# A change to a kernel

A Trainium2 kernel in raw Bass. Each change is traced through the code before it is run; then its result is given, and at the end why.

## The inputs

From the reference program:

~~~python
D_MODEL = 1024
BATCH = 1
SEQ = 256
DEPTH = 2
GRID_W = 64
CTX_LEN = 256
HEAD_DIM = 64
N_HEADS_A = 8
N_KV_A = 2
N_HEADS_B = 8
N_KV_B = 2
N_HEADS_N = 8
BRANCH_WIDTH = 8 * HEAD_DIM
N_BRANCHES = 3
Q_BLOCK = 128
WINDOW = 128
NA_ROWS = 8
NA_COLS = 16
ROPE_THETA = 10000.0
N_EXPERTS = 16
N_GROUPS = 4
EXPERTS_PER_GROUP = N_EXPERTS // N_GROUPS
TOP_K = 2
D_FF_EXPERT = 512
EPS = 1e-6
NEG_INF = -1e30
ATTN_SCALE = HEAD_DIM ** -0.5
IN_SPLITS = (N_HEADS_A * HEAD_DIM, N_KV_A * HEAD_DIM, N_KV_A * HEAD_DIM,
             N_HEADS_B * HEAD_DIM, N_KV_B * HEAD_DIM, N_KV_B * HEAD_DIM,
             N_HEADS_N * HEAD_DIM, N_HEADS_N * HEAD_DIM, N_HEADS_N * HEAD_DIM,
             N_BRANCHES * D_MODEL)
IN_COLS = sum(IN_SPLITS)
IN_OFFSETS = tuple(int(o) for o in np.cumsum(IN_SPLITS)[:-1])
kernel_name = 'hybrid_dit_parallel_attn_moe'
_drawn_inputs = setup_inputs
def setup_inputs(seed: int = 0) -> dict:
    key = jax.random.key(seed)
    ks = jax.random.split(key, 24)
    def nrm(k, shape, s):
        return jax.random.normal(k, shape, jnp.float32) * s
    return {
        'x': nrm(ks[0], (BATCH, SEQ, D_MODEL), 1.0),
        'c': nrm(ks[1], (BATCH, D_MODEL), 1.0),
        'ctx': nrm(ks[2], (BATCH, CTX_LEN, D_MODEL), 1.0),
        'c_ctx': nrm(ks[3], (D_MODEL,), 1.0),
        'w_mod': nrm(ks[4], (DEPTH, D_MODEL, 6 * D_MODEL), 0.5 * D_MODEL ** -0.5),
        'b_mod': nrm(ks[5], (DEPTH, 6 * D_MODEL), 0.02),
        'norm1': 1.0 + nrm(ks[6], (DEPTH, D_MODEL), 0.1),
        'norm2': 1.0 + nrm(ks[7], (DEPTH, D_MODEL), 0.1),
        'w_in': nrm(ks[8], (DEPTH, D_MODEL, IN_COLS), D_MODEL ** -0.5),
        'q_norm_a': 1.0 + nrm(ks[9], (DEPTH, HEAD_DIM), 0.1),
        'k_norm_a': 1.0 + nrm(ks[10], (DEPTH, HEAD_DIM), 0.1),
        'sink_b': nrm(ks[11], (DEPTH, N_HEADS_B), 1.0),
        'rpb_n': nrm(ks[12], (DEPTH, N_HEADS_N, 2 * NA_ROWS - 1, 2 * NA_COLS - 1), 0.5),
        'w_branch': nrm(ks[13], (DEPTH, N_BRANCHES, BRANCH_WIDTH, D_MODEL), BRANCH_WIDTH ** -0.5),
        'w_out': nrm(ks[14], (DEPTH, D_MODEL, D_MODEL), D_MODEL ** -0.5),
        'w_router': nrm(ks[15], (D_MODEL, N_EXPERTS), D_MODEL ** -0.5),
        'router_bias': nrm(ks[16], (N_EXPERTS,), 0.01),
        'w_e_gate': nrm(ks[17], (DEPTH, N_EXPERTS, D_MODEL, D_FF_EXPERT), D_MODEL ** -0.5),
        'w_e_up': nrm(ks[18], (DEPTH, N_EXPERTS, D_MODEL, D_FF_EXPERT), D_MODEL ** -0.5),
        'w_e_down': nrm(ks[19], (DEPTH, N_EXPERTS, D_FF_EXPERT, D_MODEL), D_FF_EXPERT ** -0.5),
        'final_norm': 1.0 + nrm(ks[20], (D_MODEL,), 0.1),
    }
def setup_inputs(seed=0):
    import zlib
    import numpy as np
    out = dict(_drawn_inputs(seed))
    spreads = {}
    factors = {'q_norm_a': 5.666, 'k_norm_a': 3.109, 'sink_b': 8.0}
    for name, (base, spread) in spreads.items():
        noise = np.random.default_rng([zlib.crc32(name.encode()), seed]).standard_normal(out[name].shape)
        drawn = base * np.exp(spread * noise) if base else spread * noise
        out[name] = jnp.asarray(drawn.astype(out[name].dtype))
    for name, factor in factors.items():
        out[name] = (out[name] * factor).astype(out[name].dtype)
    return out
~~~

## The kernel

This version passes the check below. Parts that the changes do not touch are left out, as marked.

~~~python
from contextlib import ExitStack
import concourse.bass as bass
from concourse import mybir
F32 = mybir.dt.float32
F16 = mybir.dt.float16
BF16 = mybir.dt.bfloat16
I32 = mybir.dt.int32
ALU = mybir.AluOpType
ACT = mybir.ActivationFunctionType
AX = mybir.AxisListType.X
P = 128
D = 1024
KD = D // P
L = 2
SEQ, CTX = 256, 256
NT = (SEQ + CTX) // P
NLAT = SEQ // P
DH = 64
H = 8
NB = 3
BW = H * DH
GRID_W = 64
CW = 512
NE = 16
NBIAS = 4
NPROB = 6
HALF = P // 2
HEAVY = (7, 2)
NG = 4
DFF = 512
CAP = P
PASS = NE * CAP
NMOD = 6 * D // CW
RING = (0, 1, 3, 4, 2, 5)
AHEAD = 3
H1_ROWS = (6, 7, 8, 9)
MOD_GAP = 8
MOD_BANK = (0, 1, 2, 3, 0, 1, 2, 3, 0, 1, 2, 3, 0, 4, 5, 0, 4, 5, 3, 4, 0, 1, 2, 3)
SLOTS = 6
UNIT = KD * CW
EPS = 1e-6
NEG = -1e30
A, B, N = range(NB)
Q_COL = (0, 768, 1536)
KV_COL = (512, 1280)
KN_COL, VN_COL, GATE_COL = 2048, 2560, 3072
T_IDENT = 0
T_ROPEC = T_IDENT + P
T_ROPES = T_ROPEC + NLAT * DH
T_IOTA = T_ROPES + NLAT * DH
T_RANK = T_IOTA + P
T_EBASE = T_RANK + NE
T_EPS = T_EBASE + NE
T_COLS = T_EPS + 1
M_BAND = 0
M_COLWIN = M_BAND + NLAT * CW
M_COLS = M_COLWIN + SEQ
H_PRE = 0
H_ONE = H_PRE + P
H_TOK = H_ONE + P
H_COLS = H_TOK + NT
def queries(l):
    return range(NT if l == 0 else NLAT)
def proj_units(l):
    nq = len(queries(l))
    return [("kvab", NT), ("qa", nq), ("qb", nq), ("kn", NT), ("vn", NT), ("qn", nq)]
def proj_jobs(l):
    return [(u, t) for u, n in proj_units(l) for t in range(n)]
def att_pairs(l):
    return [(b, t, j) for b in range(NB) for t in queries(l) for j in range(H // 2)]
def head(b, j, side):
    return 2 * j + side if b == N else 4 * side + j
NAT = [sum(sum(u != "vn" for u, _ in proj_jobs(x)) for x in range(l + 1)) for l in range(L)]
def biased(b, t):
    return b == B or (b == N and t < NLAT)
def merge_jobs(l):
    return [(n, half, t) for n in range(NB) for half in range(2) for t in queries(l)]
def before(jobs, l):
    return sum(len(jobs(x)) for x in range(l))
def full_rows(l, q):
    if q < 2:
        return True
    return q % 2 == 0 if l == 0 else q < 2 + HEAVY[l]
def first_row(l, q):
    return sum(CAP if full_rows(l, i) else HALF for i in range(q))
def fulls(n):
    return sum(full_rows(*divmod(i, NE)) for i in range(n))
def y_stores(l, q):
    return sum(1 if full_rows(*divmod(i, NE)) else 2 for i in range(NE * l + q + 1) if i % 2 == q % 2)
def stored_before(l, q):
    return y_stores(l, q) - (1 if full_rows(l, q) else 2)
def out_jobs(l):
    return [(t, half) for t in queries(l) for half in range(2)]
def plan_units():
# ... lines 95 to 97 left out
    def put(key, slot, dmas):
        order.append((key, slot, last[slot]))
        total[slot] += 16 * dmas
        landed[key] = (slot, total[slot])
        last[slot] = key
    for l in range(L):
        order = []
        names = [("mod", l, j) for j in range(MOD_GAP * l, NMOD)]
        names += [(u, l) for u, _ in proj_units(l)]
        names += [(x, l) for n in range(NB) for x in (f"wb{n}", f"g{n}0", f"g{n}1")] + [("wo0", l), ("wo1", l)]
        if l == 0:
            names += [("mod", 1, j) for j in range(MOD_GAP)]
        first = SLOTS - len(names) % SLOTS if l == 0 else 0
        for i, name in enumerate(names):
# ... lines 112 to 118 left out
def build(nc, t_in, out):
    x, c, ctx_in, c_ctx = t_in["x"], t_in["c"], t_in["ctx"], t_in["c_ctx"]
    sections, landed, held = plan_units()
    mod_d = nc.dram_tensor("mod_d", [L, 2, 6 * D], F32, kind="Internal").ap()
    hs_d = [nc.dram_tensor(f"hs_d{l}", [first_row(l, NE) + (NT - 1) * PASS, D], F32, kind="Internal").ap() for l in range(L)]
    h2_d = [nc.dram_tensor(f"h2_d{l}", [len(queries(l)) * P, D], F32, kind="Internal").ap() for l in range(L)]
    y_d = [nc.dram_tensor(f"y_d{l}", [first_row(l, NE) + (NT - 1) * PASS, D], F32, kind="Internal").ap() for l in range(L)]
    with ExitStack() as es:
        def sb(name, shape, dt=F32):
            return es.enter_context(nc.sbuf_tensor(name + "_sb", shape, dt))
        def sem(name):
            return es.enter_context(nc.semaphore(name))
        ring = sb("ring", [P, SLOTS, KD, CW])
        X = sb("X", [P, NT, D])
        HT = sb("HT", [P, KD, NT * P])
        QR = sb("QR", [P, NB * 4 * NT * P])
        KR = sb("KR", [P, 6 * D])
        MB = sb("MB", [P, 4 * D])
        WK = sb("WK", [P, 2 * D])
        tab = sb("tab", [P, T_COLS])
        tabh = sb("tabh", [P, H_COLS], F16)
        masks = sb("masks", [P, M_COLS], BF16)
        wr = sb("wr", [P, KD, NE])
        gq = sb("gq", [P, 2, DH])
        sink = sb("sink", [P, L, H])
        rbias = sb("rbias", [P, NE])
        ssq = sb("ssq", [P, NT])
        rms = sb("rms", [P, NT])
        rstd = sb("rstd", [P, NT])
        hss = sb("hss", [P, H])
        hrt = sb("hrt", [P, H])
        hrs = sb("hrs", [P, H])
        cT = sb("cT", [P, KD, 2])
        mx = sb("mx", [P, NPROB])
        mx2 = sb("mx2", [P, NPROB])
        nmx = sb("nmx", [P, NPROB])
        psm = sb("psm", [P, NPROB])
        rcp = sb("rcp", [P, NPROB])
        r_m = sb("r_m", [P, NT])
        r_n = sb("r_n", [P, NT])
        r_w = sb("r_w", [P, NT, 2])
        posm = sb("posm", [P, NT, NE])
        selh = sb("selh", [P, NT, NE], F16)
        slot_i = sb("slot_i", [P, 2, NT], I32)
        order = sb("order", [P, NE], I32)
        sp_idx = sb("sp_idx", [P, 1], I32)
        sp_pad = sb("sp_pad", [P, 1])
        cnt = sb("cnt", [P, 1])
        flag = sb("flag", [P, 1], I32)
        bank = [es.enter_context(nc.psum_tensor(f"bank{i}", [P, CW], F32)) for i in range(8)]
        ident = tab[:, T_IDENT:T_IDENT + P]
        WR = [ring[:, s] for s in range(SLOTS)]
        wdown = [ring[:, s].rearrange("p a b -> p (a b)").rearrange("p (k n) -> p k n", k=4) for s in range(SLOTS)]
        qT = [QR[:, b * 4 * NT * P:(b + 1) * 4 * NT * P].rearrange("p (j n) -> p j n", j=4) for b in range(NB)]
        kT = [KR[:, 0:512].rearrange("p (j n) -> p j n", j=1), KR[:, 512:1024].rearrange("p (j n) -> p j n", j=1),
              KR[:, 1024:3072].rearrange("p (j n) -> p j n", j=4)]
        vAB = KR[:, 3072:4096].rearrange("p (t b n) -> p t b n", t=NT, b=2)
        vN = KR[:, 4096:6144].rearrange("p (t n) -> p t n", t=NT)
        Y = KR[:, 0:4096].rearrange("p (t n) -> p t n", t=NT)
        gout = KR[:, 4096:6144].rearrange("p (s n) -> p s n", s=2)
        modb = MB[:, :].rearrange("p (s a n) -> p s a n", s=2, a=2)
        r_sc, r_sel, r_key, r_o1, r_o2, r_pos = (
            MB[:, NT * NE * i:NT * NE * (i + 1)].rearrange("p (t e) -> p t e", t=NT) for i in range(6))
        r_o12 = MB[:, NT * NE * 3:NT * NE * 5].rearrange("p (k t e) -> p k t e", k=2, t=NT)
        r_pair = MB[:, 512:512 + NT * NG * 6].rearrange("p (g k) -> p g k", k=6)
        r_g, r_gk = (MB[:, 640 + NT * NG * i:640 + NT * NG * (i + 1)].rearrange("p (t g) -> p t g", t=NT)
                     for i in range(2))
        r_num, r_base, r_light, r_move, r_row, r_rank = (MB[:, 1024 + NE * i:1040 + NE * i] for i in range(6))
        r_more = MB[:, 1280:1280 + NE * NE].rearrange("p (a b) -> p a b", a=NE)
        r_two = MB[:, 1536:1536 + 2 * NT * NE].rearrange("p (k t e) -> p k t e", k=2, t=NT)
        slotf = MB[:, 704:704 + 2 * NT].rearrange("p (k t) -> p k t", k=2)
        nat = [MB[:, 512 * i:512 * i + 512] for i in range(2)]
        hn_a, rope1, rope2, hsq = (MB[:, 512 * i:512 * i + 512] for i in range(2, 6))
        sbank = [bank[0], bank[1], bank[2], bank[7]]
        bias = [WK[:, SEQ * i:SEQ * i + SEQ] for i in range(NBIAS)]
        probs = [MB[:, 520 * i:520 * i + CW + 1] for i in range(NPROB)]
        hn = [WK[:, D * i:D * i + D] for i in range(2)]
        PT = [WK[:, 1024 + 512 * i:1536 + 512 * i].rearrange("p (k q) -> p k q", k=4) for i in range(2)]
        sg = [WK[:, 512 * i:512 * i + 512] for i in range(2)]
        wtmp = [WK[:, 1024 + 512 * i:1536 + 512 * i] for i in range(2)]
        junk = [[MB[:, D * t:D * t + D] for t in range(NT)],
                [WK[:, D * (t % 2):D * (t % 2) + D] for t in range(NT)],
                [QR[:, 4 * D:5 * D], QR[:, 5 * D:6 * D], KR[:, 0:D], KR[:, D:2 * D]]]
        bmod = [QR[0:2, CW * j:CW * j + CW] for j in range(NMOD)] +\
               [QR[0:2, 4 * D + CW * j:4 * D + CW * j + CW] for j in range(4)] +\
               [KR[0:2, CW * j:CW * j + CW] for j in range(4)] + [WK[0:2, CW * j:CW * j + CW] for j in range(4)]
        nrow = [[KR[0:2, 2 * D:3 * D], KR[0:2, 0:D]], [KR[0:2, 2 * D:3 * D]] * 2]
        mrow = [KR[0:2, c0:c0 + CW] for c0 in (3 * D, 3 * D + CW, D, D + CW)]
        crow = X[0:2, 3, :]
        h2n = [QR[:, D * t:D * t + D] for t in range(NT)]
        hg = [QR[:, D * i:D * i + D] for i in range(2)]
        hgT = [QR[:, 2 * D + D * i:3 * D + D * i].rearrange("p (k n) -> p k n", k=KD) for i in range(2)]
        esg = QR[:, 4096:4608]
        ea = QR[:, 4608:5120]
        eaT = QR[:, 5120:5632].rearrange("p (k n) -> p k n", k=4)
        yd = [KR[:, D * i:D * i + D] for i in range(2)]
        sp_oh = QR[:, 5632:5632 + NT * 64].bitcast(F16).rearrange("p (t n) -> p t n", t=NT)
        HTf = HT[:, :, :].rearrange("p a b -> p (a b)")
        ygat = [[W[:, D * (2 * i + k):D * (2 * i + k) + D] for k in range(2)] for W in (HTf, QR) for i in range(2)]
        w_in_slot = [sem(f"w_in_slot{s}") for s in range(SLOTS)]
        tab_in = sem("tab_in")
        const_in = sem("const_in")
        x_in = sem("x_in")
        c_in = sem("c_in")
        bmod_in = [sem(f"bmod_in{l}") for l in range(L)]
        gq_in = sem("gq_in")
        cT_mm = sem("cT_mm")
        cT_ready = sem("cT_ready")
        mod_mm = sem("mod_mm")
        mod_row = sem("mod_row")
        mod_store = [sem(f"mod_store{i}") for i in range(4)]
        modb_in = sem("modb_in")
        gout_in = sem("gout_in")
        sq_done = sem("sq_done")
        rms_done = sem("rms_done")
        dve_step = sem("dve_step")
        hn_ready = sem("hn_ready")
        h_tr = sem("h_tr")
        h_copied = sem("h_copied")
        h2_store = [sem(f"h2_store{i}") for i in range(2)]
        proj_mm = sem("proj_mm")
        hsq_done = sem("hsq_done")
        hms_done = sem("hms_done")
        hrt_done = sem("hrt_done")
        v_used = sem("v_used")
        nat_ready = sem("nat_ready")
        nat_tr = sem("nat_tr")
        nat_copied = sem("nat_copied")
        qk_mm = sem("qk_mm")
        bias_in = [sem(f"bias_in{i}") for i in range(NBIAS)]
        bias_ready = sem("bias_ready")
        nm_ready = sem("nm_ready")
        exp_done = sem("exp_done")
        p_norm = sem("p_norm")
        pt_tr = sem("pt_tr")
        pt_copied = sem("pt_copied")
        pv_mm = sem("pv_mm")
        o_copied = sem("o_copied")
        gate_mm = sem("gate_mm")
        branch_mm = sem("branch_mm")
        sig_ready = sem("sig_ready")
        merged = sem("merged")
        y_tr = sem("y_tr")
        y_copied = sem("y_copied")
        out_mm = sem("out_mm")
        x_att = sem("x_att")
        router_mm = sem("router_mm")
        score_ready = sem("score_ready")
        sel_ready = sem("sel_ready")
        pos_mm = sem("pos_mm")
        slot_ready = sem("slot_ready")
        order_ready = sem("order_ready")
        rows_put = sem("rows_put")
        rows_set = sem("rows_set")
        flag_ready = sem("flag_ready")
        hg_in = [sem(f"hg_in{i}") for i in range(2)]
        hg_tr = sem("hg_tr")
        hgT_copied = sem("hgT_copied")
        eg_mm = sem("eg_mm")
        eu_mm = sem("eu_mm")
# ... lines 279 to 292 left out
        def releases(key):
            if key[0] == "mod":
                return mod_mm, 2 * (NMOD * key[1] + key[2] + 1)
            if key[0] == "expert":
                _, l, s = key
# ... lines 298 to 315 left out
        def _(eng):
# ... lines 317 to 344 left out
            def expert_source(l, e, j):
                w = t_in[("w_e_gate", "w_e_up", "w_e_down")[j]]
                w = w[l, e] if isinstance(e, int) else w[l, bass.ds(e, 1)].rearrange("o k n -> (o k) n")
                return w.rearrange("(k p) n -> p k n", p=P)
            def load_expert(l, q, e, j):
                slot = 3 * (q % 2) + j
                if q < 2:
                    eng.wait_ge(*releases(held[l, slot][0]))
                else:
                    n = NE * l + q - 1
                    eng.wait_ge((eg_mm, eu_mm, ed_mm)[j], n * (2 if j == 2 else 1))
                dst = wdown[slot] if j == 2 else WR[slot]
                eng.dma_start(dst, expert_source(l, e, j)).then_inc(w_in_slot[slot], 16)
            def load_bias(l, n):
                t, h = divmod(n, H)
                for half in range(2):
                    r = 2 * t + half
                    dst = bias[n % NBIAS][GRID_W * half:GRID_W * half + GRID_W].rearrange("c (i k) -> c i k", i=4)
                    eng.dma_start(dst, t_in["rpb"][l, h, 7 - r:11 - r].rearrange("i c k -> c i k"))\
                        .then_inc(bias_in[n % NBIAS], 16)
            def load_biases(l):
                pairs = att_pairs(l)
                first = before(att_pairs, l) + pairs.index((N, 0, 0))
                eng.wait_ge(nat_copied, NAT[l])
                for n in range(NLAT * H):
                    if n >= NBIAS:
                        eng.wait_ge(nm_ready, 2 * first + n - NBIAS + 1)
                    load_bias(l, n)
            for l in range(L):
                for i, (key, slot, prev) in enumerate(sections[l]):
                    if prev == ("wb0", l):
                        load_biases(l)
                    if l == 0 and i == 1:
                        eng.wait_ge(c_in, 32)
                        eng.wait_ge(tab_in, 16)
                    if l == 0 and AHEAD <= i < NMOD:
                        eng.wait_ge(mod_mm, 2 * (i - AHEAD + 1))
                    if key == ("qa", 1):
                        for t in range(NT):
                            eng.wait_ge(ygat_in[t], 32)
                    load(key, slot, prev)
                for q, j in ((0, 0), (0, 1), (1, 0), (1, 1), (0, 2)):
                    load_expert(l, q, q, j)
                eng.wait_ge(order_ready, l + 1)
                here = 1
                for q in range(2, NE):
                    e = eng.value_load(order[0:1, q:q + 1], min_val=0, max_val=NE - 1)
                    load_expert(l, q, e, 0)
                    load_expert(l, q, e, 1)
                    load_expert(l, q - 1, here, 2)
                    here = e
                load_expert(l, NE - 1, here, 2)
                eng.wait_ge(flag_ready, l + 1)
                most = eng.value_load(flag[0:1, 0:1], min_val=0, max_val=NT * P)
                with eng.If(most > CAP):
                    q = sp[l]
                    for i in range(2):
                        eng.wait_ge(y_out[i], 16 * y_stores(l, NE - 2 + i))
                    with eng.Fori(0, NT - 1) as r:
                        with eng.Fori(0, NE) as e:
                            n = r * NE + e
                            eng.wait_ge(q["onehot"], n + 1)
                            for j in range(3):
                                dst = wdown[2] if j == 2 else WR[j]
                                eng.dma_start(dst, expert_source(l, e, j)).then_inc(q["w_in"], 16)
                    eng.wait_ge(q["w_in"], 48 * NE * (NT - 1))
                    eng.wait_ge(q["stored"], 16 * NE * (NT - 1))
        @block.gpsimd
        def _(eng):
            dma = eng.dma_start
            def load_bmod(l, dst, first):
                n = dst.shape[-1]
                dma(dst, t_in["b_mod"][l, CW * first:CW * first + n].unsqueeze(0).broadcast_to([2, n]))\
                    .then_inc(bmod_in[l], 16)
            def load_norm(l, i):
                dma(nrow[l][i], t_in[("norm1", "norm2")[i]][l].unsqueeze(0).broadcast_to([2, D]))\
                    .then_inc(bmod_in[l], 16)
            def store_mod(l, j):
                i = NMOD * l + j
                eng.wait_ge(mod_row, i + 1)
                dma(mod_d[l, :, CW * j:CW * j + CW], mrow[i % (2 if l else 4)]).then_inc(mod_store[i % 4], 16)
            def mod_stored(count):
                for i in range(4):
                    eng.wait_ge(mod_store[i], 4 * count)
            def load_modb(l, first):
                for s in range(2):
                    for a, part in ((0, first + 1), (1, first)):
                        dma(modb[:, s, a], mod_d[l, s, part * D:(part + 1) * D].unsqueeze(0).broadcast_to([P, D]))\
                            .then_inc(modb_in, 16)
            load_bmod(0, QR[0:2, 0:6 * D], 0)
            load_norm(0, 0)
            load_norm(0, 1)
            for j in range(NMOD):
                store_mod(0, j)
                if j == 3:
                    mod_stored(4)
                    eng.wait_ge(sq_done, NT)
                    load_modb(0, 0)
            dma(masks[:, :], t_in["masks"]).then_inc(const_in, 16)
            dma(tabh[:, :], t_in["tabh"]).then_inc(const_in, 16)
            dma(sink[:, :, :], t_in["sink_b"].unsqueeze(0).broadcast_to([P, L, H])).then_inc(const_in, 16)
            dma(rbias[:, :], t_in["router_bias"].unsqueeze(0).broadcast_to([P, NE])).then_inc(const_in, 16)
            dma(wr[:, :, :], t_in["w_router"].rearrange("(k p) e -> p k e", p=P)).then_inc(const_in, 16)
            def load_gout(l, part):
                for s in range(2):
                    dma(gout[:, s], mod_d[l, s, part * D:(part + 1) * D].unsqueeze(0).broadcast_to([P, D]))\
                        .then_inc(gout_in, 16)
            for l in range(L):
                nq = len(queries(l))
                M0, M = before(att_pairs, l), len(att_pairs(l))
                for i, name in enumerate(("q_norm_a", "k_norm_a")):
                    dma(gq[:, i], t_in[name][l].unsqueeze(0).broadcast_to([P, DH])).then_inc(gq_in, 16)
                if l == 0:
                    eng.wait_ge(const_in, 80)
                eng.wait_ge(nat_copied, NAT[l])
                some = t_in["x"][:, 0:HALF].broadcast_to([first_row(l, NE) // HALF, HALF, D])
                dma(hs_d[l][0:first_row(l, NE)].rearrange("(c p) d -> c p d", p=HALF), some).then_inc(rows_set, 16)
                for n in range(NLAT * H):
                    i = n % NBIAS
                    eng.wait_ge(bias_in[i], 32 * ((l * NLAT * H + n) // NBIAS + 1))
                    eng.tensor_tensor(bias[i], bias[i], masks[:, M_COLWIN:M_COLWIN + SEQ],
                                      ALU.add).then_inc(bias_ready, 1)
                eng.wait_ge(pv_mm, M0 + M)
                mod_stored(NMOD * (l + 1))
                load_gout(l, 2)
                load_modb(l, 3)
                if l == 0:
                    eng.wait_ge(y_tr, nq)
                    load_bmod(1, QR[0:2, 4 * D:6 * D], 0)
                    load_bmod(1, KR[0:2, 0:2 * D], 4)
                    load_norm(1, 0)
                for t in range(nq):
                    eng.wait_ge(hn_ready, NT * (2 * l + 1) + t + 1)
                    dma(h2_d[l][P * t:P * t + P], h2n[t]).then_inc(h2_store[t % 2], 16)
                eng.wait_ge(x_att, before(out_jobs, l) + 2 * nq)
                load_gout(l, 5)
                if l == 0:
                    store_mod(1, 0)
                for i in range(2):
                    eng.wait_ge(h2_store[i], 8 * (NT * l + nq))
                eng.wait_ge(rows_set, 16 * (l + 1))
                eng.wait_ge(slot_ready, l + 1)
                for t in range(nq):
                    for k in range(2):
                        eng.indirect_dma_start(hs_d[l], bass.IndirectOffsetOnAxis(ap=slot_i[:, k, t:t + 1], axis=0),
                                               h2n[t], None).then_inc(rows_put, 16)
                eng.wait_ge(rows_put, 32 * (NT * l + nq))
                def load_rows(q):
                    n = NE * l + q
                    rows = CAP if full_rows(l, q) else HALF
                    if n >= 2:
                        eng.wait_ge(hg_tr, n - 1)
                    dma(hg[q % 2][0:rows], hs_d[l][first_row(l, q):first_row(l, q) + rows]).then_inc(hg_in[q % 2], 16)
                load_rows(0)
                load_rows(1)
                if l == 0:
                    for j in range(1, 5):
                        store_mod(1, j)
                    load_norm(1, 1)
                    for j in range(5, MOD_GAP):
                        store_mod(1, j)
                    eng.wait_ge(flag_ready, 1)
                    load_bmod(1, WK[0:2, 0:2 * D], MOD_GAP)
                    load_modb(1, 0)
                for q in range(NE):
                    if q + 2 < NE:
                        load_rows(q + 2)
                    n = NE * l + q
                    eng.wait_ge(yd_lo, n + 1)
                    eng.wait_ge(yd_hi, fulls(n + 1))
                    if full_rows(l, q):
                        dma(y_d[l][first_row(l, q):first_row(l, q) + CAP], yd[q % 2]).then_inc(y_out[q % 2], 16)
                    else:
                        for half in range(2):
                            rows = slice(first_row(l, q), first_row(l, q) + HALF)
                            dma(y_d[l][rows, CW * half:CW * half + CW],
                                yd[q % 2][HALF * half:HALF * half + HALF, 0:CW]).then_inc(y_out[q % 2], 16)
                for i in range(2):
                    eng.wait_ge(y_out[i], 16 * y_stores(l, NE - 2 + i))
                def gather_outputs(table):
                    for t in range(nq):
                        for k in range(2):
                            eng.indirect_dma_start(ygat[t][k], None, table,
                                                   bass.IndirectOffsetOnAxis(ap=slot_i[:, k, t:t + 1], axis=0))\
                                .then_inc(ygat_in[t], 16)
                eng.wait_ge(flag_ready, l + 1)
                most = eng.value_load(flag[0:1, 0:1], min_val=0, max_val=NT * P)
                with eng.If(most > CAP):
                    q = sp[l]
                    with eng.Fori(0, NT - 1) as r:
                        with eng.Fori(0, NE) as e:
                            n = r * NE + e
                            eng.wait_ge(q["idx"], n + 1)
                            eng.tensor_tensor(sp_pad[:, :], rbias[:, 0:1], rbias[:, 0:1], ALU.add).then_inc(q["pad"], 1)
                            eng.indirect_dma_start(hg[0], None, h2_d[l],
                                                   bass.IndirectOffsetOnAxis(ap=sp_idx[:, 0:1], axis=0))\
                                .then_inc(q["rows_in"], 16)
                            eng.wait_ge(q["pad"], n + 1)
                            eng.wait_ge(q["y"], n + 1)
                            row = r * PASS + e * CAP + first_row(l, NE)
                            dma(y_d[l][bass.ds(row, CAP)], yd[0]).then_inc(q["stored"], 16)
                            eng.wait_ge(q["stored"], 16 * (n + 1))
                    gather_outputs(y_d[l])
                with eng.If(most <= CAP):
                    gather_outputs(y_d[l][0:first_row(l, NE)])
                if l == 0:
                    for j in range(MOD_GAP, NMOD):
                        store_mod(1, j)
            dma(modb[:, 0, 0], t_in["final_norm"].unsqueeze(0).broadcast_to([P, D])).then_inc(const_in, 16)
            for t in range(NLAT):
                eng.wait_ge(hn_ready, NT * 3 + NLAT + t + 1)
                dma(out[0, P * t:P * t + P], hn[t % 2]).then_inc(out_store, 16)
            eng.wait_ge(out_store, 16 * NLAT)
        @block.scalar
        def _(eng):
            act = eng.activation
            eng.dma_start(crow[0:1], c).then_inc(c_in, 16)
            eng.dma_start(crow[1:2], c_ctx.unsqueeze(0)).then_inc(c_in, 16)
            eng.dma_start(tab[:, :], t_in["tab"]).then_inc(tab_in, 16)
            eng.wait_ge(cT_mm, 1)
            act(cT[:, :, :].rearrange("p k s -> p (k s)"), bank[7][:, 0:2 * KD], ACT.Silu).then_inc(cT_ready, 1)
            for t in range(NLAT):
                eng.dma_start(X[:, t], x[0, P * t:P * t + P]).then_inc(x_in, 16)
            for t in range(NLAT):
                eng.dma_start(X[:, NLAT + t], ctx_in[0, P * t:P * t + P]).then_inc(x_in, 16)
            n_norm = 0
            def norm_root(t, squares):
                nonlocal n_norm
                act(squares[t], X[:, t], ACT.Square, accum_out=ssq[:, t:t + 1]).then_inc(sq_done, 1)
                n_norm += 1
                eng.wait_ge(sq_done, n_norm)
                act(rms[:, t:t + 1], ssq[:, t:t + 1], ACT.Sqrt, bias=tab[:, T_EPS:T_EPS + 1], scale=1.0 / D)\
                    .then_inc(rms_done, 1)
            def copy_h(n, t):
                eng.wait_ge(h_tr, n + 1)
                for g in range(2):
                    src = bank[4 + 2 * (t % 2) + g][:, :].rearrange("p (k q) -> p k q", k=4)
                    act(HT[:, 4 * g:4 * g + 4, P * t:P * t + P], src, ACT.Copy).then_inc(h_copied, 1)
            n_sq = 0
            n_nat = 0
            n_v = 0
            for l in range(L):
# ... lines 587 to 598 left out
                for i in range(4):
                    eng.wait_ge(mod_store[i], 4 * NMOD * (l + 1))
                jobs = proj_jobs(l)
                late = []
                def copy_nat(u, t):
                    nonlocal n_nat
                    eng.wait_ge(nat_tr, n_nat + 1)
                    src = bank[4 + n_nat % 2][:, :].rearrange("p (j q) -> p j q", j=4)
                    cols = slice(P * t, P * t + P)
                    if u == "kvab":
                        dst = KR[:, 0:1024].rearrange("p (j n) -> p j n", j=2)[:, :, cols]
                        act(dst, src[:, 0:2], ACT.Copy).then_inc(nat_copied, 1)
                    else:
                        dst = kT[N] if u == "kn" else qT["abn".index(u[1])]
                        act(dst[:, :, cols], src, ACT.Copy).then_inc(nat_copied, 1)
                    n_nat += 1
# ... lines 615 to 683 left out
                for t in range(nq):
                    eng.wait_ge(y_tr, (NT * l) + t + 1)
                    for g in range(2):
                        src = bank[4 + 2 * (t % 2) + g][:, :].rearrange("p (k q) -> p k q", k=4)
                        act(HT[:, 4 * g:4 * g + 4, P * t:P * t + P], src, ACT.Copy).then_inc(y_copied, 1)
                for t in range(nq):
                    eng.wait_ge(x_att, before(out_jobs, l) + 2 * (t + 1))
# ... lines 691 to 694 left out
                eng.wait_ge(router_mm, l + 1)
                act(r_sc[:, 0:nq].rearrange("p t e -> p (t e)"), bank[3][:, 0:nq * NE], ACT.Sigmoid)\
                    .then_inc(score_ready, 1)
                def copy_hgT(q):
                    n = NE * l + q
                    eng.wait_ge(hg_tr, n + 1)
                    if n >= 2:
                        eng.wait_ge(eu_mm, n - 1)
                    if full_rows(l, q):
                        for g in range(2):
                            src = bank[6 + g][:, :].rearrange("p (k q) -> p k q", k=4)
                            act(hgT[q % 2][:, 4 * g:4 * g + 4], src, ACT.Copy).then_inc(hgT_copied, 1)
                    else:
                        src = bank[6][:, :].rearrange("p (k q) -> p k q", k=KD)
                        act(hgT[q % 2][:, :, 0:HALF], src, ACT.Copy).then_inc(hgT_copied, 1)
                def silu(q):
                    n = NE * l + q
                    eng.wait_ge(eg_mm, n + 1)
                    if n:
                        eng.wait_ge(ea_ready, n)
                    if full_rows(l, q):
                        act(esg, bank[0][:, :], ACT.Silu).then_inc(silu_done, 1)
                    else:
                        act(esg[0:HALF], bank[0][HALF:P, :], ACT.Silu).then_inc(silu_done, 1)
                def store_hi(q):
                    n = NE * l + q
                    if full_rows(l, q):
                        eng.wait_ge(ed_mm, 2 * n + 2)
                        if n >= 2:
                            eng.wait_ge(y_out[q % 2], 16 * stored_before(l, q))
                        act(yd[q % 2][:, CW:D], bank[5][:, :], ACT.Copy).then_inc(yd_hi, 1)
                copy_hgT(0)
                silu(0)
                copy_hgT(1)
                for q in range(1, NE):
                    silu(q)
                    if q + 1 < NE:
                        copy_hgT(q + 1)
                    store_hi(q - 1)
                store_hi(NE - 1)
                eng.wait_ge(flag_ready, l + 1)
                most = eng.value_load(flag[0:1, 0:1], min_val=0, max_val=NT * P)
                with eng.If(most > CAP):
                    q = sp[l]
                    for i in range(2):
                        eng.wait_ge(y_out[i], 16 * y_stores(l, NE - 2 + i))
                    with eng.Fori(0, (NT - 1) * NE) as n:
                        eng.wait_ge(q["hg_tr"], n + 1)
                        for g in range(2):
                            src = bank[6 + g][:, :].rearrange("p (k q) -> p k q", k=4)
                            act(hgT[0][:, 4 * g:4 * g + 4], src, ACT.Copy).then_inc(q["hgT"], 1)
                        eng.wait_ge(q["up_mm"], n + 1)
                        act(esg, bank[0][:, :], ACT.Silu).then_inc(q["silu"], 1)
            for t in range(NLAT):
                eng.wait_ge(x_moe, NT + t + 1)
                norm_root(t, junk[2])
        @block.vector
        def _(eng):
            tt, ts, stt = eng.tensor_tensor, eng.tensor_scalar, eng.scalar_tensor_tensor
            steps = [0]
            def link(ins):
                ins.then_inc(dve_step, 1)
                steps[0] += 1
                eng.wait_ge(dve_step, steps[0])
            def mod_rows(i):
                l, j = divmod(i, NMOD)
                if j == 0:
                    eng.wait_ge(bmod_in[l], 16 * 3)
                if i == NMOD + MOD_GAP:
                    eng.wait_ge(bmod_in[l], 16 * 5)
                eng.wait_ge(mod_mm, 2 * (i + 1))
                n = 2 if l else 4
                if i >= n:
                    eng.wait_ge(mod_store[(i - n) % 4], 16 * ((i - n) // 4 + 1))
                row, b = mrow[i % n], bmod[i]
                made = [bank[MOD_BANK[i]][HALF * side:HALF * side + 2, :] for side in range(2)]
                part, half = divmod(j, 2)
                link(tt(row, made[1], b, ALU.add))
                if part in (1, 4):
                    link(tt(row, row, made[0], ALU.add))
                    stt(row, row, 1.0, nrow[l][part // 4][:, CW * half:CW * half + CW], ALU.add, ALU.mult)\
                        .then_inc(mod_row, 1)
                else:
                    tt(row, row, made[0], ALU.add).then_inc(mod_row, 1)
            n_hn = 0
            n_norm = 0
            def inverse_root(t):
                nonlocal n_norm
                n_norm += 1
                eng.wait_ge(rms_done, n_norm)
                link(eng.reciprocal(rstd[:, t:t + 1], rms[:, t:t + 1]))
            def modulated(t, dst):
                nonlocal n_hn
                s = 0 if t < NLAT else 1
                inverse_root(t)
                if n_hn >= 2:
                    eng.wait_ge(h_tr, n_hn - 1)
                link(stt(dst, X[:, t], rstd[:, t:t + 1], modb[:, s, 0], ALU.mult, ALU.mult))
                tt(dst, dst, modb[:, s, 1], ALU.add).then_inc(hn_ready, 1)
                n_hn += 1
            n_hsq, n_nat = 0, 0
            for i in range(NMOD):
                mod_rows(i)
                if i in H1_ROWS:
                    t = H1_ROWS.index(i)
                    if t == 0:
                        eng.wait_ge(modb_in, 64)
                    modulated(t, hn[t % 2])
            eng.wait_ge(tab_in, 16)
            for l in range(L):
                nq = len(queries(l))
                eng.wait_ge(gq_in, 32 * (l + 1))
                def heads(v, k):
                    return v.rearrange("p (h d) -> p h d", h=k)
                def normed(pb, k, gain, scale_in_root):
                    nonlocal n_hsq
                    eng.wait_ge(hsq_done, n_hsq + 1)
                    link(eng.tensor_reduce(hss[:, 0:k], heads(hsq[:, 0:k * DH], k), AX, ALU.add))
                    if scale_in_root:
                        ts(hss[:, 0:k], hss[:, 0:k], DH * EPS, None, ALU.add).then_inc(hms_done, 1)
                    else:
                        ts(hss[:, 0:k], hss[:, 0:k], 1.0 / DH, EPS, ALU.mult, ALU.add).then_inc(hms_done, 1)
                    n_hsq += 1
                    eng.wait_ge(hrt_done, n_hsq)
                    link(eng.reciprocal(hrs[:, 0:k], hrt[:, 0:k]))
                    o = heads(hn_a[:, 0:k * DH], k)
                    link(tt(o, heads(pb, k), hrs[:, 0:k].unsqueeze(2).broadcast_to([P, k, DH]), ALU.mult))
                    return o, gq[:, gain].unsqueeze(1).broadcast_to([P, k, DH])
                def rotate(v, k, t, dst, view):
                    r1, r2 = rope1[:, 0:k * DH], rope2[:, 0:k * DH]
                    cos = tab[:, T_ROPEC + DH * t:T_ROPEC + DH * t + DH].unsqueeze(1).broadcast_to([P, k, DH])
                    tt(heads(r1, k), heads(v, k), cos, ALU.mult)
                    v5 = v.rearrange("p (h a x i) -> p h a x i", a=2, x=2, i=16)
                    o5 = r2.rearrange("p (h a x i) -> p h a x i", a=2, x=2, i=16)
                    for xx in range(2):
                        c0 = T_ROPES + DH * t + 32 * xx
                        sin = tab[:, c0:c0 + 32].rearrange("p (a i) -> p a i", a=2).unsqueeze(1)\
                            .broadcast_to([P, k, 2, 16])
                        ins = tt(o5[:, :, :, xx], v5[:, :, :, 1 - xx], sin, ALU.mult)
                    link(ins)
                    return tt(view(dst, False), view(r1, True), view(r2, True), ALU.add)
                def pair_view(v, source):
                    if source:
                        return v.rearrange("p (g j d) -> p g j d", g=2, j=4)
                    return v.rearrange("p (j g d) -> p g j d", g=2, j=4)
                def same_view(v, source):
                    return v
# ... lines 842 to 953 left out
                def bc(v, k):
                    return v.unsqueeze(2).broadcast_to([P, nq, k])
                R = [P, nq, NE]
# ... lines 957 to 974 left out
                def per_group(v):
                    return v.rearrange("p t g -> p (t g)").unsqueeze(2).broadcast_to([P, nq * NG, NG])
# ... lines 977 to 988 left out
                if l == 0:
                    mod_rows(NMOD)
                def per_expert(v):
                    return v.unsqueeze(1).broadcast_to(R)
# ... lines 993 to 1053 left out
                if l == 0:
                    for i in range(1, MOD_GAP):
                        mod_rows(NMOD + i)
                def gated(q):
                    n = NE * l + q
                    eng.wait_ge(silu_done, n + 1)
                    eng.wait_ge(eu_mm, n + 1)
                    if n:
                        eng.wait_ge(ea_tr, n)
                    if full_rows(l, q):
                        tt(ea, esg, bank[1][:, :], ALU.mult).then_inc(ea_ready, 1)
                    else:
                        tt(ea[0:HALF], esg[0:HALF], bank[0][0:HALF, :], ALU.mult).then_inc(ea_ready, 1)
                def store_lo(q):
                    n = NE * l + q
                    eng.wait_ge(ed_mm, 2 * n + (1 if full_rows(l, q) else 2))
                    if n >= 2:
                        eng.wait_ge(y_out[q % 2], 16 * stored_before(l, q))
                    eng.tensor_copy(yd[q % 2][:, 0:CW], bank[4][:, :]).then_inc(yd_lo, 1)
                def copy_eaT(q):
                    n = NE * l + q
                    rows = P if full_rows(l, q) else HALF
                    eng.wait_ge(ea_tr, n + 1)
                    eng.tensor_copy(eaT[:, :, 0:rows], bank[2][:, 0:4 * rows].rearrange("p (k q) -> p k q", k=4))\
                        .then_inc(eaT_copied, 1)
# ... lines 1079 to 1111 left out
                def add_experts(t):
                    eng.wait_ge(ygat_in[t], 32 * (l + 1))
                    y0, y1 = ygat[t]
                    link(ts(y0, y0, r_w[:, t, 0:1], None, ALU.mult))
                    link(stt(y0, y1, r_w[:, t, 1:2], y0, ALU.mult, ALU.add))
                    link(tt(y0, y0, gout[:, 0 if t < NLAT else 1], ALU.mult))
                    tt(X[:, t], X[:, t], y0, ALU.add).then_inc(x_moe, 1)
                    eng.wait_ge(x_moe, NT * l + t + 1)
                if l == 0:
                    for t in range(NT):
                        if t < 2:
                            mod_rows(NMOD + MOD_GAP + t)
                        add_experts(t)
                        if t == 1:
# ... lines 1126 to 1128 left out
                        if t == 1:
                            mod_rows(2 * NMOD - 2)
                            mod_rows(2 * NMOD - 1)
                    modulated(NT - 1, hn[(NT - 1) % 2])
                else:
# ... lines 1134 to 1140 left out
        def _(eng):
            mm = eng.matmul
            def arrived(key):
                slot, n = landed[key]
                eng.wait_ge(w_in_slot[slot], n)
                return slot
# ... lines 1147 to 1154 left out
            def transposes(src, dst, count):
                for k in range(count):
                    ins = mm(dst[:, P * k:P * k + P], src[:, P * k:P * k + P], ident,
                             start=True, stop=True, is_transpose=True)
                return ins
            def transpose_h(t, src=hn):
                nonlocal n_h
                eng.wait_ge(hn_ready, n_h + 1)
                if n_h >= 2 and t >= 2:
                    eng.wait_ge(h_copied, 2 * (n_h - 1))
                for g in range(2):
                    ins = transposes(src[t % len(src)][:, CW * g:CW * g + CW], bank[4 + 2 * (t % 2) + g], 4)
                ins.then_inc(h_tr, 1)
                n_h += 1
            def modulation(i):
                slot, use = arrived(("mod", *divmod(i, NMOD))), MOD_BANK[i]
                before_it = [k for k in range(i) if MOD_BANK[k] == use]
                if before_it:
                    eng.wait_ge(mod_row, before_it[-1] + 1)
                for k in range(KD // 2):
                    for side in range(2):
                        ins = mm(bank[use][HALF * side:HALF * side + 2, :], cT[:, KD // 2 * side + k, :],
                                 WR[slot][:, KD // 2 * side + k], start=(k == 0), stop=(k == KD // 2 - 1))
                        if k == KD // 2 - 1:
                            ins.then_inc(mod_mm, 1)
            for i in range(NMOD):
                modulation(i)
                if i - 2 in H1_ROWS:
                    transpose_h(H1_ROWS.index(i - 2))
            for t in range(NT):
                if H1_ROWS[t] + 2 >= NMOD:
                    transpose_h(t)
            n_nat, n_v, n_all_att = 0, 0, 0
            for l in range(L):
# ... lines 1189 to 1195 left out
                def transpose_nat(u):
                    nonlocal n_nat
                    eng.wait_ge(nat_ready, n_nat + 1)
                    if n_nat - n_nat0 >= 2:
                        eng.wait_ge(nat_copied, n_nat - 1)
                    transposes(nat[n_nat % 2], bank[4 + n_nat % 2], 2 if u == "kvab" else 4).then_inc(nat_tr, 1)
                    n_nat += 1
                for j, (u, t) in enumerate(jobs):
                    slot = arrived((u, l))
                    if j < NT:
# ... lines 1206 to 1210 left out
                        eng.wait_ge(h_copied, 2 * (NT * 2 * l + t + 1))
                        eng.wait_ge(mod_row, NMOD * (l + 1) - 3 + j)
                    if j >= 4:
                        past = jobs[:j - 3]
# ... lines 1215 to 1218 left out
                    for k in range(KD):
                        ins = mm(bank[j % 4][:, :], HT[:, k, P * t:P * t + P], WR[slot][:, k],
                                 start=(k == 0), stop=(k == KD - 1))
                    ins.then_inc(proj_mm, 1)
# ... lines 1223 to 1274 left out
                for i, (n, half, t) in enumerate(merge_jobs(l)):
# ... lines 1276 to 1279 left out
                    for k in range(KD):
                        ins = mm(bank[i % 2][:, :], HT[:, k, P * t:P * t + P], WR[wg][:, k],
                                 start=(k == 0), stop=(k == KD - 1))
                    ins.then_inc(gate_mm, 1)
# ... lines 1284 to 1294 left out
                def router(t):
                    eng.wait_ge(h_copied, 2 * (NT * (2 * l + 1) + t + 1))
                    for k in range(KD):
                        ins = mm(bank[3][:, NE * t:NE * t + NE], HT[:, k, P * t:P * t + P], wr[:, k],
                                 start=(k == 0), stop=(k == KD - 1))
                    return ins
                for i, (t, half) in enumerate(out_jobs(l)):
# ... lines 1302 to 1305 left out
                    for k in range(KD):
                        ins = mm(bank[i % 3][:, :], HT[:, k, P * t:P * t + P], WR[slot][:, k],
                                 start=(k == 0), stop=(k == KD - 1))
                    ins.then_inc(out_mm, 1)
# ... lines 1310 to 1319 left out
                if l == 0:
                    modulation(NMOD)
                eng.wait_ge(sel_ready, l + 1)
                ones = tabh[:, H_ONE:H_ONE + P]
# ... lines 1324 to 1330 left out
                if l == 0:
                    for i in range(1, MOD_GAP):
                        modulation(NMOD + i)
                base = {s: held[l, s][1] for s in range(SLOTS)}
                def copies(n):
                    return n + fulls(n)
                def rows_of(src, q, dst, count):
                    if full_rows(l, q):
                        return transposes(src, dst, count)
                    for k in range(count):
                        ins = mm(dst[:, HALF * k:HALF * k + HALF], src[0:HALF, P * k:P * k + P],
                                 ident[0:HALF, 0:HALF], start=True, stop=True, is_transpose=True)
                    return ins
                def transpose_rows(q):
                    n = NE * l + q
                    eng.wait_ge(hg_in[q % 2], 16 * (n // 2 + 1))
                    if n:
                        eng.wait_ge(hgT_copied, copies(n))
                    if full_rows(l, q):
                        for g in range(2):
                            ins = transposes(hg[q % 2][:, CW * g:CW * g + CW], bank[6 + g], 4)
                    else:
                        ins = rows_of(hg[q % 2], q, bank[6], KD)
                    ins.then_inc(hg_tr, 1)
                def weights(q, j):
                    slot = 3 * (q % 2) + j
                    eng.wait_ge(w_in_slot[slot], base[slot] + 16 * (q // 2 + 1))
                    return slot
# ... lines 1359 to 1406 left out
                def transpose_a(q):
                    n = NE * l + q
                    eng.wait_ge(ea_ready, n + 1)
                    if n:
                        eng.wait_ge(eaT_copied, n)
                    rows_of(ea, q, bank[2], 4).then_inc(ea_tr, 1)
# ... lines 1413 to 1454 left out
                if l == 0:
                    eng.wait_ge(eaT_copied, NE)
                    for j in range(MOD_GAP, NMOD):
                        modulation(NMOD + j)
def tables():
    import numpy as np
# ... lines 1461 to 1479 left out
    masks[:, M_COLWIN:M_COLWIN + SEQ] = np.tile(win, (1, 4))
# ... lines 1481 to 1489 left out
def kernel(**inputs):
# ... lines 1491 to 1499 left out
    t_in = {k: nc.dram_tensor(k, v.shape, mybir.dt.from_np(v.dtype), kind="ExternalInput").ap()
            for k, v in arrays.items()}
    out = nc.dram_tensor("out", (1, SEQ, D), F32, kind="ExternalOutput").ap()
    build(nc, t_in, out)
    return run(nc, [arrays], core_ids=[0]).results[0]["out"]
~~~

## The check

Each version is built for the chip and then run in the instruction-level simulator with its race detector on. The run must end, and the outputs must be finite and agree with the reference within bounds. A version can fail by a data race, a semaphore race, a deadlock, NaN or inf, wrong values, a read of memory that it has not written, or a refusal by the build. The simulator fills memory that was never written with NaN and refuses most reads of bytes that still belong to an earlier tile.

## Change 1, to the kernel above

~~~diff
--- before.py
+++ after.py
@@ -204,6 +204,7 @@
                [KR[0:2, CW * j:CW * j + CW] for j in range(4)] + [WK[0:2, CW * j:CW * j + CW] for j in range(4)]
         nrow = [[KR[0:2, 2 * D:3 * D], KR[0:2, 0:D]], [KR[0:2, 2 * D:3 * D]] * 2]
         mrow = [KR[0:2, c0:c0 + CW] for c0 in (3 * D, 3 * D + CW, D, D + CW)]
+        mrow1 = [HT[0:2, j, :] for j in range(MOD_GAP)] + [mrow[j % 2] for j in range(MOD_GAP, NMOD)]
         crow = X[0:2, 3, :]
         h2n = [QR[:, D * t:D * t + D] for t in range(NT)]
         hg = [QR[:, D * i:D * i + D] for i in range(2)]
@@ -422,7 +423,7 @@
             def store_mod(l, j):
                 i = NMOD * l + j
                 eng.wait_ge(mod_row, i + 1)
-                dma(mod_d[l, :, CW * j:CW * j + CW], mrow[i % (2 if l else 4)]).then_inc(mod_store[i % 4], 16)
+                dma(mod_d[l, :, CW * j:CW * j + CW], mrow1[j] if l else mrow[j % 4]).then_inc(mod_store[i % 4], 16)
             def mod_stored(count):
                 for i in range(4):
                     eng.wait_ge(mod_store[i], 4 * count)
@@ -505,10 +506,12 @@
                         store_mod(1, j)
                     eng.wait_ge(flag_ready, 1)
                     load_bmod(1, WK[0:2, 0:2 * D], MOD_GAP)
+                    mod_stored(NMOD + MOD_GAP)
                     load_modb(1, 0)
+                load_rows(2)
                 for q in range(NE):
-                    if q + 2 < NE:
-                        load_rows(q + 2)
+                    if q + 3 < NE:
+                        load_rows(q + 3)
                     n = NE * l + q
                     eng.wait_ge(yd_lo, n + 1)
                     eng.wait_ge(yd_hi, fulls(n + 1))
@@ -763,10 +766,10 @@
                 if i == NMOD + MOD_GAP:
                     eng.wait_ge(bmod_in[l], 16 * 5)
                 eng.wait_ge(mod_mm, 2 * (i + 1))
-                n = 2 if l else 4
-                if i >= n:
-                    eng.wait_ge(mod_store[(i - n) % 4], 16 * ((i - n) // 4 + 1))
-                row, b = mrow[i % n], bmod[i]
+                last_use = i - 4 if l == 0 else i - 2 if j >= MOD_GAP + 2 else -1
+                if last_use >= 0:
+                    eng.wait_ge(mod_store[last_use % 4], 16 * (last_use // 4 + 1))
+                row, b = mrow1[j] if l else mrow[j % 4], bmod[i]
                 made = [bank[MOD_BANK[i]][HALF * side:HALF * side + 2, :] for side in range(2)]
                 part, half = divmod(j, 2)
                 link(tt(row, made[1], b, ALU.add))
~~~

### Trace

1. The hunks, in the diff's order.
- Hunk 1 adds `mrow1`: `HT[0:2, j, :]` for j = 0..7, then `mrow[j % 2]` for j = 8..11.
- Hunk 2 makes `store_mod` read `mrow1[j]` in layer 1 and `mrow[j % 4]` in layer 0; semaphores `mod_row`, `mod_store[i % 4]`.
- Hunk 3 adds `mod_stored(NMOD + MOD_GAP)` before `load_modb(1, 0)`, adds `load_rows(2)` before the expert loop, and prefetches `load_rows(q + 3)`; touches `hg`, `hg_in`, `hg_tr`, `yd_lo`, `yd_hi`, `y_out`.
- Hunk 4 replaces the reuse wait in `mod_rows` by `last_use` and writes to `mrow1[j]` in layer 1.

2. Shapes. `NMOD` = 6·1024/512 = 12, `MOD_GAP` = 8, `KD` = 8. `HT` is [128, 8, 512], so `HT[0:2, j, :]` is [2, 512] fp32 in SBUF, matching `CW` and `mod_d[l, :, CW*j:CW*j+CW]`. It starts at partition 0, as do `bmod[i]` and `nrow`, so the SBUF inputs of `stt(row, row, 1.0, nrow…)` share a start partition. VectorE writes each row in `tt(row, made[1], b, ALU.add)` before the DMA reads it behind `mod_row`. No new allocation.

3. Layer 0 waits. i = 4 gives `last_use` 0, `mod_store[0] >= 16`; i = 11 gives 7, `mod_store[3] >= 32`. These equal the old values with n = 4.

4. Layer 1 waits. For j = 0..9 `last_use` is -1. For i = 22 it is 20: `mod_store[0] >= 96`; stores 0, 4, 8, 12, 16, 20 give 96. For i = 23 it is 21: `mod_store[1] >= 96`. j = 8 and 9 write `mrow[0]`, `mrow[1]`, last read by layer-0 stores 8 and 9. GpSimd passed `mod_stored(12)` before `load_modb(0, 3)`, and VectorE consumes that `modb`, so those reads are behind it.

5. `mod_stored(20)` waits each `mod_store[i] >= 80`. Stores 0..19 put five DMAs on each semaphore, 5·16 = 80, the full count issued at that point. All of `store_mod(1, 0..7)` precede it on GpSimd, so it can be met, and it orders the `mod_d` writes before `load_modb(1, 0)` reads them. This restores the order the removed VectorE waits used to supply.

6. Can two stores in flight on one `mod_store` semaphore fool a wait? Stores 12 and 16 now share `mod_store[0]` with no wait between them. The waits on it at intermediate values (64 for layer 1) are gone; the remaining ones are 48 (before store 12 is issued), 80 and 96. Each names the total issued up to then, so no partial sum meets it.

7. Does the write to `HT` meet the router's reads? `mod_rows(NMOD)` writes `HT[0:2, 0, :]` after `eng.wait_ge(mod_mm, 26)`. TensorE issues `modulation(NMOD)` after the `router(t)` matmuls that read `HT`. The Trainium skill, PSUM page, states that matmuls start and complete in program order, so the increment on the modulation matmul follows the router's reads, and the router itself waited on `h_copied` for ScalarE's writes. The exact place of the `router` calls is left out. Later `HT` is reused through `ygat` gathers, which GpSimd issues after `mod_stored(20)`; that line closes the stores' reads.

8. `load_rows` by hand, layer 0. `full_rows(0, q)` is true for q = 0, 1 and even q. `load_rows(2)` waits `hg_tr >= 1` and writes `hg[0]`, whose reader, transpose 0, has then finished. On trip q GpSimd first calls `load_rows(q + 3)`, waiting `hg_tr >= n - 1` with n = q + 3, that is `hg_tr >= q + 2`: `transpose_rows(q + 1)` must have completed. Only afterwards does it wait `yd_lo`, `yd_hi` and store y(q). Trip 0 needs transpose 1, trip 6 needs transpose 7, trip 12 (loading 15) needs transpose 13. Before the change the `load_rows(q + 2)` of trip q needed only transpose q.

9. Buffer and semaphore safety of the deeper prefetch. `hg[q % 2]` is overwritten only after transpose q-2. `hg_in[q % 2]` gets its next increment only after that transpose, which itself waited `16 * (n // 2 + 1)`, so one DMA is in flight per semaphore. Layer 1: `load_rows(0)` has n = 16 and waits `hg_tr >= 15`; `load_rows(2)` waits 17, transpose n = 16. The counts hold.

10. Does store y(q) now close a cycle? It depends on `transpose_rows(q + 1)`, which needs `hg_in` for q+1 (loaded on trip q-2) and `hgT_copied >= copies(q + 1)`, i.e. `copy_hgT(q)`. ScalarE order is `silu(q-1)`, `copy_hgT(q)`, `store_hi(q-2)`; before it stands `store_hi(q-3)`, which needs `y_out` of store q-5. That is an earlier trip. VectorE `store_lo(q)` needs store q-2, also earlier.

11. The TensorE side. A cycle needs TensorE to block, before `transpose_rows(q + 1)`, on something that waits for store y(q). Store y(q) gates `store_lo(q + 2)` and `store_hi(q + 2)`, which free banks 4 and 5 for `down(q + 3)`. TensorE must run transpose q+1 before `up_gate(q + 1)` and so before `down(q + 1)`; `down(q + 3)` lies later still. ScalarE places `copy_hgT(q + 1)` before `store_hi(q - 1)`, which already forces transpose q+1 ahead of y(q)'s `yd_hi` on full trips. The TensorE expert loop order is left out, but data dependence alone puts transpose q+1 ahead of `down(q + 3)`. No cycle forms.

12. The new wait's neighbours on GpSimd. `mod_stored(20)` stands before `load_rows(2)`. It needs `mod_row >= 20`, which `store_mod(1, 7)` already waited for, plus DMA completion only. `modulation(13..19)` precede the expert loop on TensorE, so none depends on expert 2's rows.

13. Removed waits. Old j = 0, 1 waited for stores 10, 11 on `mrow`; the new targets are in `HT`. Old j = 8, 9 waited for stores 18, 19; those now read `HT` rows 6, 7. Is `mrow[0]`, in `KR[0:2, 3072:3584]`, otherwise in use at j = 8? `yd` covers 0..2048, `nrow[1]` 2048..3072, `gout` 4096 onward; `Y` was transposed long before. At j = 10 the wait of step 4 covers store 20. GpSimd issues stores 20..23 after the gathers, and `add_experts` waits on those gathers only, so VectorE's order j = 8, tile 0, j = 9, tile 1, j = 10 proceeds.

14. Weighing. No certain fault appears; counts match in steps 4, 5 and 9, and step 11 finds no cycle. The riskiest new access is VectorE's write into `HT[0:2, j, :]` beside the router matmuls and the later gathers, closed by `eng.wait_ge(mod_mm, 2 * (i + 1))` on one side and `mod_stored(NMOD + MOD_GAP)` on the other. The version is forecast to pass.

Verdict before the run: it passes the check (chance of passing: 80 in 100).

### Result

The version passed the check. It also gave the right result on a Trainium2 chip.

## Why change 1 passed

A near version failed with a data race:

~~~text
RaceCondition: Single-core race (core 0)
READ(mod_d) without proper synchronization with prior op WRITE(mod_d) that updates mod_store2 to 64, but this READ only waited on mod_store2 >= 48. Both are SDMA packets (numbered per (queue, engine) ring, over the whole run, in the order their producers registered them): prior is packets on SWDGE queue 0 (qPoolDynamic) engines 0,1,2,3,4,5,6,7,8,9,10,11,12,13,14,15 (#54 on engine 0); current is packets on SWDGE queue 0 (qPoolDynamic) engines 0,1,2,3,4,5,6,7,8,9,10,11,12,13,14,15 (#62 on engine 0): the two DMAs spray these bytes over their engines differently (or the simulator does not know whi [cut]
[cut]
~~~

From that version to this one:

~~~diff
--- before.py
+++ after.py
@@ -507,4 +507,5 @@
                     eng.wait_ge(flag_ready, 1)
                     load_bmod(1, WK[0:2, 0:2 * D], MOD_GAP)
+                    mod_stored(NMOD + MOD_GAP)
                     load_modb(1, 0)
                 load_rows(2)
~~~

The weak place is `load_modb(1, 0)`. It reads parts 1 and 0 of `mod_d[1]`, columns 0 to 2047, which `store_mod(1, 0..3)` write (stores 12 to 15). The old kernel ordered the two through VectorE. `mod_rows` waited for store i − 2, so rows 14 to 17 waited for stores 12 to 15, and `store_mod(1, 7)` waited `mod_row >= 20`. The new `last_use` is −1 for j = 0..9, so that chain is gone.

The rule comes from the Trainium skill, "DMA: Bandwidth & Descriptors": a DMA that reads what an earlier DMA wrote must wait on that DMA's completion semaphore, and a shared queue gives no order. `mod_stored(NMOD + MOD_GAP)` waits 4·20 = 80 on each `mod_store` semaphore, five stores of 16, before the read.

The near version lacks only that line. Its message names the write that takes `mod_store2` to 64. Stores 2, 6, 10 and 14 give 64, so it is `store_mod(1, 2)`, columns 1024 to 1535. The reader is likely the first DMA of `load_modb(1, 0)`, part 1. Its 48 is 4·12, likely from `mod_stored(NMOD * (l + 1))` in layer 0. The near version on a chip: not run.

The trace in hindsight. The forecast was right. Step 5 decided it: `mod_stored(20)` waits 80 per semaphore before `load_modb(1, 0)` reads `mod_d`.

Step 6 is false in "the remaining ones are 48 (before store 12 is issued), 80 and 96". `mod_store[0]` is also waited at 16 (`mod_stored(4)`, `mod_rows(4)`) and at 32 (`mod_rows(8)`). Both equal the total issued at that point.

Step 14 ranked the `HT` write riskiest, while the near version's race is the `mod_d` read.

Step 7 rested on the left-out place of the `router` calls. Step 11 rested on the left-out `down`, `up_gate` and TensorE expert loop. The run ended with no race reported, which settles both for the check.

To carry over. When a change drops buffer-reuse waits on a DMA store's semaphore because the source gets its own buffer, list every later reader of the store's DRAM destination. Check that each one still waits for the full completion count, since the dropped wait may have been its only order.
